# FFN phase: which hidden-pair operands stay in SBUF between the input and output projections, and the order in which pairs are produced

A Trainium2 kernel in Tile, reviewed for correctness before it was run.

## The reference

~~~python
import math
import jax, jax.numpy as jnp
from jax import lax
import numpy as np
D_MODEL = 1024
BATCH = 1
SEQ = 1024
DEPTH = 1
EPS = 1e-6
N_BRANCH = 3
BRANCH_W = D_MODEL // 2
SSM_GROUP = 16
SSM_GROUPS = BRANCH_W // SSM_GROUP
SSM_STATE = 64
DT_MIN = 1e-3
DT_MAX = 1e-1
HEAD_DIM = 64
ATT_HEADS = BRANCH_W // HEAD_DIM
DILATED_PATTERNS = ((128, 1), (512, 4), (2048, 16))
N_PAT = len(DILATED_PATTERNS)
ATT_BLOCK = 128
ATT_SCALE = HEAD_DIM ** -0.5
CONV_WIDTH = 31
D_FF = -(-(8 * D_MODEL) // (3 * 256)) * 256
COL_U = BRANCH_W
COL_Q = N_PAT * BRANCH_W
COL_KV = BRANCH_W
COL_CONV = 2 * BRANCH_W
COL_GATE = N_BRANCH * D_MODEL
SPLIT_POINTS = (COL_U,
                COL_U + COL_Q,
                COL_U + COL_Q + COL_KV,
                COL_U + COL_Q + 2 * COL_KV,
                COL_U + COL_Q + 2 * COL_KV + COL_CONV)
IN_COLS = SPLIT_POINTS[-1] + COL_GATE
kernel_name = 'hybrid_s5_dilated_attn_conformer_conv_block'
def rms_norm(x, g):
    xf = x.astype(jnp.float32)
    y = xf * lax.rsqrt(jnp.mean(xf * xf, axis=-1, keepdims=True) + EPS)
    return (y * g.astype(jnp.float32)).astype(x.dtype)
def _complex_affine_combine(e1, e2):
    a1r, a1i, b1r, b1i = e1
    a2r, a2i, b2r, b2i = e2
    return (a1r * a2r - a1i * a2i,
            a1r * a2i + a1i * a2r,
            a2r * b1r - a2i * b1i + b2r,
            a2r * b1i + a2i * b1r + b2i)
def s5_branch(u, lam_re, lam_im, log_dt, b_re, b_im, c_re, c_im, d_skip, w_glu):
    bsz, seq, _ = u.shape
    f32 = jnp.float32
    uf = u.astype(f32).reshape(bsz, seq, SSM_GROUPS, SSM_GROUP)
    lam_re = lam_re.astype(f32)
    lam_im = lam_im.astype(f32)
    dt = jnp.exp(log_dt.astype(f32))[:, None]
    mag = jnp.exp(lam_re * dt)
    ab_re = mag * jnp.cos(lam_im * dt)
    ab_im = mag * jnp.sin(lam_im * dt)
    nr, ni = ab_re - 1.0, ab_im
    den = lam_re * lam_re + lam_im * lam_im
    z_re = ((nr * lam_re + ni * lam_im) / den)[..., None]
    z_im = ((ni * lam_re - nr * lam_im) / den)[..., None]
    b_re = b_re.astype(f32)
    b_im = b_im.astype(f32)
    bb_re = z_re * b_re - z_im * b_im
    bb_im = z_re * b_im + z_im * b_re
    bu_re = jnp.einsum('blgh,gph->blgp', uf, bb_re)
    bu_im = jnp.einsum('blgh,gph->blgp', uf, bb_im)
    a_re = jnp.broadcast_to(ab_re, (1, seq, SSM_GROUPS, SSM_STATE))
    a_im = jnp.broadcast_to(ab_im, (1, seq, SSM_GROUPS, SSM_STATE))
    _, _, s_re, s_im = lax.associative_scan(
        _complex_affine_combine, (a_re, a_im, bu_re, bu_im), axis=1)
    y = (jnp.einsum('blgp,ghp->blgh', s_re, c_re.astype(f32))
         - jnp.einsum('blgp,ghp->blgh', s_im, c_im.astype(f32)))
    y = y.reshape(bsz, seq, BRANCH_W) + d_skip.astype(f32) * uf.reshape(bsz, seq, BRANCH_W)
    y = jax.nn.gelu(y).astype(u.dtype)
    z = y @ w_glu
    return z[..., :D_MODEL] * jax.nn.sigmoid(z[..., D_MODEL:])
def _dilated_group(q, k, v, window, dilation):
    bsz, seq, nh, hd = q.shape
    ls = seq // dilation
    nb = -(-ls // ATT_BLOCK)
    lp = nb * ATT_BLOCK
    w_sub = window // dilation
    def to_sub(t):
        t = t.reshape(bsz, ls, dilation, nh, hd).transpose(0, 2, 3, 1, 4)
        t = jnp.pad(t, ((0, 0), (0, 0), (0, 0), (0, lp - ls), (0, 0)))
        return t.reshape(bsz, dilation, nh, nb, ATT_BLOCK, hd)
    def with_prev(t):
        prev = jnp.pad(t, ((0, 0), (0, 0), (0, 0), (1, 0), (0, 0), (0, 0)))[:, :, :, :-1]
        return jnp.concatenate([prev, t], axis=4)
    qb = to_sub(q)
    kc = with_prev(to_sub(k))
    vc = with_prev(to_sub(v))
    s = jnp.einsum('bdhnqe,bdhnke->bdhnqk', qb, kc).astype(jnp.float32) * ATT_SCALE
    qi = jnp.arange(ATT_BLOCK)[:, None]
    kj = jnp.arange(2 * ATT_BLOCK)[None, :]
    dist = qi - kj + ATT_BLOCK
    kpos = jnp.arange(nb)[:, None, None] * ATT_BLOCK + kj[None] - ATT_BLOCK
    valid = (dist >= 0) & (dist <= w_sub) & (kpos >= 0)
    s = jnp.where(valid, s, -jnp.inf)
    m = jnp.max(s, axis=-1, keepdims=True)
    p = jnp.exp(s - m)
    den = jnp.sum(p, axis=-1, keepdims=True)
    o = jnp.einsum('bdhnqk,bdhnke->bdhnqe', p, vc.astype(jnp.float32)) / den
    lse = (m + jnp.log(den))[..., 0]
    o = o.reshape(bsz, dilation, nh, lp, hd)[:, :, :, :ls]
    o = o.transpose(0, 3, 1, 2, 4).reshape(bsz, seq, nh, hd)
    lse = lse.reshape(bsz, dilation, nh, lp)[:, :, :, :ls]
    lse = lse.transpose(0, 3, 1, 2).reshape(bsz, seq, nh)
    return o, lse
def dilated_attention(q, k, v):
    outs, lses = [], []
    for p_idx, (window, dilation) in enumerate(DILATED_PATTERNS):
        o, lse = _dilated_group(q[:, :, p_idx], k, v, window, dilation)
        outs.append(o)
        lses.append(lse)
    wts = jax.nn.softmax(jnp.stack(lses, axis=0), axis=0)
    return jnp.sum(wts[..., None] * jnp.stack(outs, axis=0), axis=0)
def conformer_conv(cv, conv_w, conv_b, ln_g, ln_b, w_pw2):
    a, g = jnp.split(cv, 2, axis=-1)
    h = a * jax.nn.sigmoid(g)
    h = lax.conv_general_dilated(
        h, conv_w[:, None, :], window_strides=(1,),
        padding=[(CONV_WIDTH - 1, 0)],
        dimension_numbers=('NWC', 'WIO', 'NWC'),
        feature_group_count=BRANCH_W) + conv_b
    hf = h.astype(jnp.float32)
    mu = jnp.mean(hf, axis=-1, keepdims=True)
    var = jnp.mean(jnp.square(hf - mu), axis=-1, keepdims=True)
    hn = (hf - mu) * lax.rsqrt(var + EPS) * ln_g.astype(jnp.float32) + ln_b.astype(jnp.float32)
    h = jax.nn.silu(hn).astype(cv.dtype)
    return h @ w_pw2
def setup_inputs(seed: int = 0) -> dict:
    key = jax.random.key(seed)
    ks = jax.random.split(key, 24)
    f32 = jnp.float32
    def nrm(k, shape, scale):
        return jax.random.normal(k, shape, f32) * scale
    lam_im_base = jnp.pi * jnp.arange(SSM_STATE, dtype=f32)
    return {
        'x': nrm(ks[0], (BATCH, SEQ, D_MODEL), 1.0),
        'norm1_g': 1.0 + nrm(ks[1], (DEPTH, D_MODEL), 0.05),
        'w_in': nrm(ks[2], (DEPTH, D_MODEL, IN_COLS), D_MODEL ** -0.5),
        'b_gate': nrm(ks[3], (DEPTH, COL_GATE), 0.02),
        'ssm_lambda_re': -0.5 + nrm(ks[4], (DEPTH, SSM_GROUPS, SSM_STATE), 0.01),
        'ssm_lambda_im': lam_im_base + nrm(ks[5], (DEPTH, SSM_GROUPS, SSM_STATE), 0.01),
        'ssm_log_dt': jax.random.uniform(ks[6], (DEPTH, SSM_GROUPS), f32,
                                         math.log(DT_MIN), math.log(DT_MAX)),
        'ssm_b_re': nrm(ks[7], (DEPTH, SSM_GROUPS, SSM_STATE, SSM_GROUP), (2 * SSM_GROUP) ** -0.5),
        'ssm_b_im': nrm(ks[8], (DEPTH, SSM_GROUPS, SSM_STATE, SSM_GROUP), (2 * SSM_GROUP) ** -0.5),
        'ssm_c_re': nrm(ks[9], (DEPTH, SSM_GROUPS, SSM_GROUP, SSM_STATE), SSM_STATE ** -0.25),
        'ssm_c_im': nrm(ks[10], (DEPTH, SSM_GROUPS, SSM_GROUP, SSM_STATE), SSM_STATE ** -0.25),
        'ssm_d': nrm(ks[11], (DEPTH, BRANCH_W), 1.0),
        'w_ssm_glu': nrm(ks[12], (DEPTH, BRANCH_W, 2 * D_MODEL), BRANCH_W ** -0.5),
        'w_att_up': nrm(ks[13], (DEPTH, BRANCH_W, D_MODEL), BRANCH_W ** -0.5),
        'conv_w': nrm(ks[14], (DEPTH, CONV_WIDTH, BRANCH_W), CONV_WIDTH ** -0.5),
        'conv_b': nrm(ks[15], (DEPTH, BRANCH_W), 0.02),
        'conv_ln_g': 1.0 + nrm(ks[16], (DEPTH, BRANCH_W), 0.05),
        'conv_ln_b': nrm(ks[17], (DEPTH, BRANCH_W), 0.02),
        'w_conv_pw2': nrm(ks[18], (DEPTH, BRANCH_W, D_MODEL), BRANCH_W ** -0.5),
        'w_out': nrm(ks[19], (DEPTH, D_MODEL, D_MODEL), D_MODEL ** -0.5),
        'norm2_g': 1.0 + nrm(ks[20], (DEPTH, D_MODEL), 0.05),
        'w_ffn_in': nrm(ks[21], (DEPTH, D_MODEL, 2 * D_FF), D_MODEL ** -0.5),
        'w_ffn_out': nrm(ks[22], (DEPTH, D_FF, D_MODEL), D_FF ** -0.5),
        'final_g': 1.0 + nrm(ks[23], (D_MODEL,), 0.05),
    }
def reference(x, norm1_g, w_in, b_gate, ssm_lambda_re, ssm_lambda_im, ssm_log_dt,
              ssm_b_re, ssm_b_im, ssm_c_re, ssm_c_im, ssm_d, w_ssm_glu, w_att_up,
              conv_w, conv_b, conv_ln_g, conv_ln_b, w_conv_pw2, w_out,
              norm2_g, w_ffn_in, w_ffn_out, final_g):
    bsz, seq, _ = x.shape
    for l in range(DEPTH):
        h = rms_norm(x, norm1_g[l])
        proj = h @ w_in[l]
        u, q, k, v, cv, g = jnp.split(proj, SPLIT_POINTS, axis=-1)
        y_s = s5_branch(u, ssm_lambda_re[l], ssm_lambda_im[l], ssm_log_dt[l],
                        ssm_b_re[l], ssm_b_im[l], ssm_c_re[l], ssm_c_im[l],
                        ssm_d[l], w_ssm_glu[l])
        q = q.reshape(bsz, seq, N_PAT, ATT_HEADS, HEAD_DIM)
        k = k.reshape(bsz, seq, ATT_HEADS, HEAD_DIM)
        v = v.reshape(bsz, seq, ATT_HEADS, HEAD_DIM)
        o = dilated_attention(q, k, v).astype(x.dtype).reshape(bsz, seq, BRANCH_W)
        y_a = o @ w_att_up[l]
        y_c = conformer_conv(cv, conv_w[l], conv_b[l], conv_ln_g[l], conv_ln_b[l], w_conv_pw2[l])
        gate = jax.nn.sigmoid((g + b_gate[l]).astype(jnp.float32)).astype(x.dtype)
        gate = gate.reshape(bsz, seq, N_BRANCH, D_MODEL)
        merged = gate[:, :, 0] * y_s + gate[:, :, 1] * y_a + gate[:, :, 2] * y_c
        x = x + merged @ w_out[l]
        h = rms_norm(x, norm2_g[l])
        z = h @ w_ffn_in[l]
        x = x + (jax.nn.silu(z[..., :D_FF]) * z[..., D_FF:]) @ w_ffn_out[l]
    return rms_norm(x, final_g)
_drawn_inputs = setup_inputs
def setup_inputs(seed=0):
    import zlib
    import numpy as np
    out = dict(_drawn_inputs(seed))
    spreads = {}
    factors = {'b_gate': 8.0,
     'ssm_lambda_re': 200.0,
     'conv_b': 4.196,
     'conv_ln_g': 2.803,
     'conv_ln_b': 8.0,
     'ssm_lambda_im': 35.0,
     'ssm_log_dt': 37.312,
     'ssm_b_re': 48.296,
     'ssm_b_im': 48.656,
     'ssm_c_re': 48.368,
     'ssm_c_im': 48.168}
    for name, (base, spread) in spreads.items():
        noise = np.random.default_rng([zlib.crc32(name.encode()), seed]).standard_normal(out[name].shape)
        drawn = base * np.exp(spread * noise) if base else spread * noise
        out[name] = __import__('jax').numpy.asarray(drawn.astype(out[name].dtype))
    for name, factor in factors.items():
        out[name] = (out[name] * factor).astype(out[name].dtype)
    return out
~~~

## The kernel before

This version passed the check below.

Parts that the change does not touch are left out, as marked.

~~~python
import math
from contextlib import ExitStack, nullcontext
import numpy as np
import concourse.bass as bass
import concourse.tile as tile
from concourse import mybir
F32 = mybir.dt.float32
F32R = mybir.dt.float32r
AF = mybir.ActivationFunctionType
ALU = mybir.AluOpType
PSUM = bass.MemoryType.PSUM
DRAM = bass.MemoryType.DRAM
P = 128
T = 1024
D = 1024
KD = D // P
BW = 512
KB = BW // P
HP = 4
DFF = 2816
NFF = DFF // P
NPR = NFF // 2
GROUPS = ((0, 1, 2), (3, 4, 5), (6, 7, 8), (9, 10))
AHEAD = 3
GAHEAD = 4
TAPS = 31
EPS = 1e-6
BIG = 1e30
NJ = 2
L = 8
NC = T // L
C_N1, C_N2, C_FG, C_BG, C_CB, C_LG, C_LB, C_DS, NVEC = 0, 8, 16, 24, 48, 52, 56, 60, 64
S_LR, S_LI, S_DT, S_BR, S_BI, S_CR, S_CI = 0, 16, 32, 48, 304, 560, 816
NSSM = 1072
K_ID, K_EYE, K_M0, K_M1, K_SEL = 0, 128, 144, 400, 1040
NCON = 1552
PI2 = 2 * math.pi
CW1 = 6.28125
CW2 = float(np.float32(math.floor((PI2 - CW1) * 2**21) / 2**21))
CW3 = float(np.float32(PI2 - CW1 - CW2))
MAGIC = 12582912.0
LN2 = (0.693359375, -2.12194440e-4)
HALVES = (slice(0, 512), slice(512, 1024))
QUARTERS = tuple(slice(256 * q, 256 * q + 256) for q in range(4))
KEEP = 4
PRODUCTS = (1, 5, 2, 6, 4, 3, 7)
BANK = {1: "u", 6: "u", 7: "u", 5: "y", 3: "y", 2: "v", 4: "z"}
def constants():
    con = np.zeros((P, NCON), np.float32)
    con[:, K_ID:K_ID + P] = np.eye(P)
    q = np.arange(P)[:, None]
    k = np.arange(2 * P)[None]
    s = 2 * (np.arange(P) % 64) + np.arange(P) // 64
    con[:, K_M0:K_M0 + 2 * P] = np.where((k >= q) & (k - P <= q), 0.0, BIG)
    for par in range(2):
        at = K_M1 + par * 320
        for kap in range(2):
            d = (2 * s[:, None] + par) - (2 * np.arange(P)[None] + kap)
            con[:, at + kap * P:at + (kap + 1) * P] = np.where((d >= 0) & (d <= 128), 0.0, BIG)
        con[:, at + 2 * P:at + 320] = np.where(q % 64 >= np.arange(64)[None], 0.0, BIG)
    for j in range(2):
        for u in range(2):
            con[4 * u + 2 * j + np.arange(P) // 64, K_SEL + (2 * j + u) * P + np.arange(P)] = 1.0
    con[np.arange(P), K_EYE + np.arange(P) % 16] = 1.0
    return con
def perm(z):
    return z.rearrange("p (i b a r) -> p r a b i", b=2, a=2, r=4)
class Body:
    def __init__(self, tc, ins, out):
        self.tc, self.nc, self.i, self.out = tc, tc.nc, ins, out
        nc = tc.nc
        self.V, self.A, self.G, self.PE = nc.vector, nc.scalar, nc.gpsimd, nc.tensor
        self.ahead = []
        self.bufs = {"wraw": 2, "whi": 3, "wlo": 3, "t2": 4, "g": 4, "s": 2, "pt": 1, "pv": 1}
    def psum(self, tag="g", shape=(P, 512), name="ps"):
        return self.pp.tile(list(shape), F32, tag=tag, name=name, bufs=self.bufs[tag])
    def wtile(self, tag, n, dt=F32):
        return self.wp.tile([P, 4, P], dt, tag=tag, name=tag, bufs=self.bufs[tag])[:, :n, :]
    def weights(self, src, n, eng=None):
        raw, hi, lo = self.wtile("wraw", n), self.wtile("whi", n, F32R), self.wtile("wlo", n, F32R)
        self.nc.sync.dma_start(out=raw, in_=src)
        eng.tensor_copy(hi, raw) if eng else self.A.activation(hi, raw, AF.Copy)
        self.G.tensor_tensor(out=lo, in0=raw, in1=hi.bitcast(F32), op=ALU.subtract)
        return hi, lo
    def split(self, src, hi, lo, eng):
        self.A.activation(hi, src, AF.Copy)
        eng.tensor_tensor(out=lo, in0=src, in1=hi.bitcast(F32), op=ALU.subtract)
    def wino(self, blocks, n, xc, after, banks=None, skip=(), only=PRODUCTS):
        V, PE = self.V, self.PE
        raw, left = {}, {}
        banks = {} if banks is None else banks
        sums = [p for p in only if p not in skip]
        def load(key):
            if key not in raw:
                raw[key] = self.wtile("wraw", n)
                self.nc.sync.dma_start(out=raw[key], in_=blocks[key])
            return raw[key]
        def total(p, a, b, op):
            left[p] = self.wtile("wsum", n)
            V.tensor_tensor(out=left[p], in0=a, in1=b, op=op)
            return left[p]
        for p in sums:
            if p in (1, 2, 4):
                left[p] = load({1: 11, 2: 12, 4: 22}[p])
            elif p == 5:
                total(5, load(21), load(22), ALU.add)
            elif p == 6:
                total(6, left[5], load(11), ALU.subtract)
                total(7, load(11), load(21), ALU.subtract)
            elif p == 3:
                total(3, load(12), left[6], ALU.subtract)
            hi, lo = self.wtile("whi", n, F32R), self.wtile("wlo", n, F32R)
            self.split(left[p], hi, lo, self.G)
            b = BANK[p]
            first = b not in banks
            if first:
                banks[b] = self.psum()
            o = banks[b]
            for k, (xh, xl) in enumerate(xc[p]):
                PE.matmul(o, hi[:, k, :], xh, start=first and k == 0, stop=False, skip_group_check=not first)
                PE.matmul(o, hi[:, k, :], xl, start=False, stop=False, skip_group_check=not first)
            for k, (xh, xl) in enumerate(xc[p]):
                self.mm = PE.matmul(o, lo[:, k, :], xh, start=False, stop=k == n - 1, skip_group_check=not first).ins
            after[p](banks)
        return banks
    def right_sides(self, b11, b12, b21, b22, put):
        V = self.V
        put(1, b11)
        V.tensor_tensor(out=b11, in0=b12, in1=b11, op=ALU.subtract)
        put(5, b11)
        put(2, b21)
        V.tensor_tensor(out=b11, in0=b22, in1=b11, op=ALU.subtract)
        put(6, b11)
        V.tensor_tensor(out=b21, in0=b21, in1=b11, op=ALU.subtract)
        put(4, b21)
        put(3, b22)
        V.tensor_tensor(out=b12, in0=b22, in1=b12, op=ALU.subtract)
        put(7, b12)
    def gemm(self, src, xh, xl, cols=HALVES):
        return self.gemms([src], xh, xl, cols)[0]
    def gemms(self, srcs, xh, xl, cols=HALVES):
        n = srcs[0].shape[1]
        ps = [[self.psum()[:, 0:t.stop - t.start] for t in cols] for _ in srcs]
        for k0 in range(0, n, 4):
            m = min(4, n - k0)
            for p, src in zip(ps, srcs):
                hi, lo = self.ahead.pop(0) if self.ahead else self.weights(src[:, k0:k0 + m, :], m)
                for o, t in zip(p, cols):
                    for k in range(m):
                        first, last = k0 + k == 0, k0 + k == n - 1
                        self.PE.matmul(o, hi[:, k, :], xh[k0 + k][:, t], start=first, stop=False)
                        self.PE.matmul(o, hi[:, k, :], xl[k0 + k][:, t], start=False, stop=False)
                        self.mm = self.PE.matmul(o, lo[:, k, :], xh[k0 + k][:, t], start=False, stop=last).ins
        return ps
    def rstd(self, parts, n, after=None, col=None):
        nb = parts[0].shape[1] // P
        queue = lambda: self.tc.issue_after(after) if after is not None else nullcontext()
        st = self.psum("s")
        with queue():
            for b in range(nb):
                for z in parts:
                    self.PE.matmul(st[:, b:b + 1], z[:, b * P:(b + 1) * P], self.ones[:, 0:1], start=z is parts[0], stop=z is parts[-1])
        sm = self.cp.tile([P, 4, 4], F32, tag="sm", name="sm", bufs=2)
        v, y, w = (sm[:, a, 0:nb] for a in range(3))
        self.V.tensor_scalar(out=v, in0=st[:, 0:nb], scalar1=1.0 / n, scalar2=EPS, op0=ALU.mult, op1=ALU.add)
        self.V.reciprocal(out=w, in_=v)
        self.A.activation(y, w, AF.Sqrt)
        self.V.scalar_tensor_tensor(out=w, in0=y, scalar=-0.5, in1=y, op0=ALU.mult, op1=ALU.mult)
        self.V.tensor_tensor(out=w, in0=w, in1=v, op=ALU.mult)
        self.V.scalar_tensor_tensor(out=y, in0=w, scalar=1.5, in1=y, op0=ALU.add, op1=ALU.mult)
        if col is not None:
            self.V.tensor_copy(col, y)
        bc = self.psum("s")
# ... lines 174 to 177 left out
    def fill(self, pool, n):
        pool.tile([P, n // 4], F32, name="fill")
    def vec(self, c, n=1):
        return self.vecs[:, c:c + n]
    def run(self):
        tc, nc, V, A, G, PE = self.tc, self.nc, self.V, self.A, self.G, self.PE
        with ExitStack() as st:
            enter = st.enter_context
            self.cp = enter(tc.tile_pool(name="const", bufs=1))
            self.dp = enter(tc.tile_pool(name="dram", bufs=1, space=DRAM))
            early = ExitStack()
            self.wp = early.enter_context(tc.tile_pool(name="w", bufs=1))
            self.pp = early.enter_context(tc.tile_pool(name="ps", bufs=1, space=PSUM))
            self.consts()
            pool = lambda name, side="left": tc.tile_pool(name=name, bufs=1, side=side, reuse_waits="tile")
            right = ExitStack()
            with pool("s5c") as self.sc, pool("h") as self.hp:
# ... lines 195 to 215 left out
                with pool("gt") as self.gp, pool("br") as self.bp:
                    self.mg = [self.mp.tile([P, T], F32, tag="mg", name=f"mg{m}", bufs=KD + 1) for m in range(KD)]
# ... lines 218 to 232 left out
            self.pp = enter(tc.tile_pool(name="ps2", bufs=1, space=PSUM, reuse_waits="tile"))
# ... lines 234 to 239 left out
    def consts(self):
        nc, cp, V, G = self.nc, self.cp, self.V, self.G
        self.vecs = cp.tile([P, NVEC], F32, name="vecs")
        self.ones = cp.tile([P, P], F32, name="ones")
        V.memset(self.ones, 1.0)
        warm = cp.tile([P, 1], F32, name="warm")
        self.A.activation(warm, self.ones[:, 0:1], AF.Tanh)
        self.con = con = cp.tile([P, P + 16], F32, name="con")
        self.ident = con[:, 0:P]
        self.eye = con[:, P:P + 16]
        self.tmp = lambda shape, name="t2", dt=F32: self.wp.tile(shape, dt, tag="t2", name=name, bufs=self.bufs["t2"])
    def norm1(self):
        nc, V, A, G, PE = self.nc, self.V, self.A, self.G, self.PE
        with self.tc.tile_pool(name="xin", bufs=1, reuse_waits="tile") as xp:
            xs = [xp.tile([P, T], F32, name=f"x{k}") for k in range(KD)]
# ... lines 255 to 266 left out
            ss = [xp.tile([P, 512], F32, name=f"ss{h}") for h in range(2)]
            self.hh = [self.hp.tile([P, T], F32R, name=f"hh{k}") for k in range(KD)]
            self.hl = [self.hp.tile([P, T], F32R, name=f"hl{k}") for k in range(KD)]
# ... lines 270 to 284 left out
            self.hbg = self.cp.tile([P, 24], F32, name="hbg")
            V.tensor_scalar(out=self.hbg, in0=self.vec(C_BG, 24), scalar1=0.5, scalar2=None, op0=ALU.mult)
            self.rb = self.hp.tile([P, T], F32, name="rb")
            self.rcol = self.sc.tile([P, KD], F32, name="rcol")
            for h, t in enumerate(HALVES):
                A.activation(self.rb[:, t], self.rstd([ss[h]], D, col=self.rcol[:, 4 * h:4 * h + 4]), AF.Copy)
    def att_setup(self):
        self.hcw = self.ap3.tile([P, 4 * TAPS], F32, name="hcw")
        self.nc.sync.dma_start(out=self.hcw, in_=self.i["vecs"][:, NVEC:])
        self.V.tensor_scalar(out=self.hcw, in0=self.hcw, scalar1=0.5, scalar2=None, op0=ALU.mult)
        msk = self.ap2.tile([P, 896], F32, name="msk")
# ... lines 296 to 298 left out
        sel = self.ap5.tile([P, T], F32, tag="kn", name="selw", bufs=2)[0:8, 0:512]
        self.nc.sync.dma_start(out=sel, in_=self.i["con"][0:8, K_SEL:K_SEL + 512])
        self.sel = self.ap4.tile([8, 4, P], F32R, name="sel")
        self.V.tensor_copy(self.sel.rearrange("p a b -> p (a b)"), sel)
        self.stat = self.ap4.tile([P, 2, 8, 2, 4], F32, name="stat")
        self.n0, self.n1 = {}, {}
        self.od = [self.dp.tile([P, T], F32, name=f"od{p}") for p in range(HP)]
    def project_v(self):
        self.vd = self.dp.tile([T, BW], F32, name="vd")
# ... lines 308 to 321 left out
    def project(self, hp):
        A, V, G, PE = self.A, self.V, self.G, self.PE
        win = self.i["win"]
        v = self.ap5.tile([P, 2, 8, P], F32, tag="v", name="v", bufs=2)
# ... lines 326 to 330 left out
        kn = self.ap5.tile([P, T], F32, tag="kn", name="kn", bufs=2)
        q0 = self.ap1.tile([P, T], F32, tag="q0", name="q0")
# ... lines 333 to 337 left out
        for a in (1, 2):
            q = self.ap2.tile([P, 4, 2, 2, 64], F32, tag=f"q{a}", name=f"q{a}")
# ... lines 340 to 344 left out
    def soft(self, s, mask, c0, c1, pt, a, nm, den):
        w = self.ap2.tile([P, 320], F32, tag="sp", name="sp", bufs=2)
# ... lines 347 to 349 left out
    def turn(self, pt, kts):
# ... lines 351 to 354 left out
        w = self.ap2.tile([P, 2, 2, P], F32, tag="ptT", name="ptT", bufs=2)
# ... lines 356 to 362 left out
    def attend0(self, hp):
        v, kn, q0 = self.qkv[:3]
        vn = v[:, 0]
        PE = self.PE
        n0 = self.n0[hp] = self.ap4.tile([P, T], F32, tag="n0", name="n0", bufs=2)
        for b in range(8):
            c0 = 128 if b == 0 else 0
            pt = self.ap2.tile([P, 2, 320], F32, tag="p", name="p", bufs=2)
# ... lines 371 to 386 left out
    def attend1(self, hp):
        v, kn, _, q1, q2 = self.qkv
        vp = v[:, 1]
        PE = self.PE
        kp = self.ap2.tile([P, 8, P], F32, tag="kp", name="kp")
        classes = lambda z: z.rearrange("p (i a r) -> p r a i", a=2, r=4)
        self.V.tensor_copy(kp.rearrange("p (r a) i -> p r a i", r=4), classes(kn))
        n1 = self.n1[hp] = self.ap4.tile([P, T], F32, tag="n1", name="n1", bufs=2)
        for j in range(8):
            r4, par = j // 2, j % 2
            pt = self.ap2.tile([P, 2, 320], F32, tag="p", name="p", bufs=2)
# ... lines 398 to 420 left out
    def merge(self, half):
        A, V, G, PE = self.A, self.V, self.G, self.PE
        r1 = self.ap3.tile([8, T], F32, tag="r1", name="r1")
# ... lines 424 to 433 left out
        e = self.ap4.tile([P, 8, 2, 4], F32, tag="e", name="e")
        m = self.ap4.tile([P, 8, 4], F32, tag="em", name="em")
        d = self.ap4.tile([P, 2, 8, 4], F32, tag="ed", name="ed")
# ... lines 437 to 446 left out
        rh, rl = (self.ap4.tile([8, T], F32R, tag=f"r{z}", name=f"r{z}") for z in "hl")
# ... lines 448 to 462 left out
    def conv_in(self, ct):
        A, V = self.A, self.V
        if ct == 0:
            self.cx = {}
            self.cd = [self.dp.tile([P, T], F32, name=f"cd{c}") for c in range(KB)]
        win = self.i["win"]
        pa, pg = self.gemms([win[24 + ct], win[28 + ct]], self.hh, self.hl)
        cx = self.cx[ct] = self.ap3.tile([P, TAPS - 1 + T], F32, tag="cx", name="cx", bufs=2)
# ... lines 471 to 479 left out
    def conv(self, ct):
        V = self.V
        cx = self.cx[ct]
        cy = self.ap3.tile([P, T], F32, tag="cy", name="cy", bufs=2)
# ... lines 484 to 489 left out
    def conv_norm(self):
        A, V, G, PE = self.A, self.V, self.G, self.PE
        self.acts = self.act_tiles()
        for h in range(2):
            t = slice(512 * h, 512 * h + 512)
            cy = [self.vp.tile([P, 512], F32, tag="cn", name="cn", bufs=8) for _ in range(KB)]
            for ct in range(KB):
                self.nc.sync.dma_start(out=cy[ct], in_=self.cd[ct][:, t])
            ss = self.vp.tile([P, 512], F32, tag="css", name="css", bufs=2)
# ... lines 499 to 503 left out
            ss = self.vp.tile([P, 512], F32, tag="css", name="css", bufs=2)
# ... lines 505 to 523 left out
    def project_u(self):
        self.ud = self.dp.tile([BW, L, NC], F32, name="ud")
        self.yd = self.dp.tile([BW, L, NC], F32, name="yd")
        self.kd = self.dp.tile([32, 16, P], F32, name="kd")
        for ct in range(KB):
            if ct % 2:
                w = self.ap5.tile([P, L, NC], F32, tag="kn", name="uw", bufs=2)
            else:
                w = self.ap5.tile([P, 2, L, NC], F32, tag="v", name="uw", bufs=2)[:, 0]
            for h, ps in enumerate(self.gemm(self.i["win"][ct], self.hh, self.hl)):
                order = lambda z: z.rearrange("p (c t) -> p t c", t=L)
                self.V.tensor_tensor(out=w[:, :, 64 * h:64 * h + 64], in0=order(ps), in1=order(self.rb[:, 512 * h:512 * h + 512]), op=ALU.mult)
            self.nc.sync.dma_start(out=self.ud[ct * P:(ct + 1) * P], in_=w)
    def reduce_angle(self, a, w, n):
        V = self.V
# ... lines 539 to 543 left out
    def exp(self, o, x, w, wi):
        V = self.V
# ... lines 546 to 559 left out
    def s5_params(self):
        V, A, G, PE, sp = self.V, self.A, self.G, self.PE, self.sp
        prm = sp.tile([P, S_CR], F32, name="prm")
        cri = self.sc.tile([P, 512], F32, name="cri")
# ... lines 564 to 566 left out
        sm = sp.tile([P, 12, 16], F32, name="s5sm")
# ... lines 568 to 571 left out
        ew = sp.tile([P, 3, 2, 16], F32, name="ew")
        ei = sp.tile([P, 2, 16], mybir.dt.int32, name="ei")
# ... lines 574 to 578 left out
        mr = self.sc.tile([P, 2, 16], F32, name="mr")
        self.exp(mr, ew[:, 2], ew[:, 0], (ei, ew[:, 1]))
        mag, rho = mr[:, 0], mr[:, 1]
        aa = sp.tile([P, 2, 8, 16], F32, tag="tab", name="ang")
# ... lines 583 to 589 left out
        cs = self.sc.tile([P, 2, 7, 16], F32, name="cs")
        c1 = sp.tile([P, 2, 16], F32, name="c1")
# ... lines 592 to 597 left out
        pw = self.sc.tile([P, 2, 9, 16], F32, name="pw")
# ... lines 599 to 624 left out
        bb = self.sc.tile([P, 2, 16, 16], F32, name="bb")
        tb = sp.tile([P, 16, 16], F32, tag="zw", name="tb")
# ... lines 627 to 636 left out
    def s5(self):
# ... lines 638 to 641 left out
        NG = 2 * NJ
# ... lines 643 to 648 left out
        for e in range(16 // NJ):
            js = slice(e * NJ, (e + 1) * NJ)
            ca = sp.tile([P, 2, NJ, 9, 16], F32, tag="ca", name="ca")
            w = sp.tile([P, NJ, 9, 16], F32, tag="caw", name="caw")
# ... lines 653 to 661 left out
            hs = sp.tile([P, NG, P], F32, tag="hs", name="hs")
# ... lines 663 to 666 left out
            gm = sp.tile([P, 2, NJ, 8, 16], F32, tag="gm", name="gm")
            gw = sp.tile([P, NJ, 8, 16], F32, tag="gw", name="gw")
# ... lines 669 to 677 left out
            gt = sp.tile([P, NJ, 2, P], F32, tag="gt", name="gt")
# ... lines 679 to 683 left out
            bd = sp.tile([P, 2, NJ, 32], F32, tag="bd", name="bd")
# ... lines 685 to 694 left out
            km = sp.tile([P, P], F32, tag="km", name="km")
# ... lines 696 to 700 left out
            tm = sp.tile([P, NG, P], F32, tag="tm", name="tm")
# ... lines 702 to 705 left out
            ug = sp.tile([P, NG, NC], F32, tag="ug", name="ug")
# ... lines 707 to 716 left out
            tab = sp.tile([P, 2, NJ, NC], F32, tag="tab", name="tab")
            z = sp.tile([P, 2, NJ, NC], F32, tag="z", name="z")
            w = sp.tile([P, NJ, NC], F32, tag="zw", name="zw")
# ... lines 720 to 739 left out
            rc = sp.tile([P, NJ, NC], F32, tag="rc", name="rc")
# ... lines 741 to 746 left out
            es = sp.tile([P, NG, NC], F32, tag="es", name="es")
# ... lines 748 to 750 left out
            x1 = sp.tile([P, NJ, NC], F32, tag="x1", name="x1")[:, :, 0:NC - 1]
# ... lines 752 to 758 left out
            yg = sp.tile([P, NG, NC], F32, tag="yg", name="yg")
# ... lines 760 to 767 left out
    def gate(self, m, b, t=None):
        if t is None:
            t = self.gp.tile([P, T], F32, tag="gate", name="gate", bufs=2)
# ... lines 771 to 775 left out
    def act_tiles(self):
        return ([self.bp.tile([P, T], F32R, tag=f"ah{k}", name=f"ah{k}") for k in range(KB)],
                [self.bp.tile([P, T], F32R, tag=f"al{k}", name=f"al{k}") for k in range(KB)])
# ... lines 779 to 799 left out
                self.V.scalar_tensor_tensor(out=f, in0=gt[:, t], scalar=1.0, in1=ps, op0=ALU.add, op1=ALU.mult)
                self.G.tensor_tensor(out=self.mg[m][:, t], in0=self.mg[m][:, t], in1=f, op=ALU.add)
    def branch_s(self):
        ah, al = self.act_tiles()
        for k in range(KB):
            h3, l3 = (z.rearrange("p (c t) -> p t c", t=L) for z in (ah[k], al[k]))
            for t in (0, 4):
                y = self.tmp([P, 4, NC])
                self.nc.sync.dma_start(out=y, in_=self.yd[k * P:(k + 1) * P, t:t + 4, :])
                self.A.activation(h3[:, t:t + 4], y, AF.Copy)
                self.V.tensor_tensor(out=l3[:, t:t + 4], in0=y, in1=h3[:, t:t + 4].bitcast(F32), op=ALU.subtract)
        self.mh, self.ml = [], []
        for m in range(KD):
            gt = self.gate(m, 0)
            pa = self.gemm(self.i["wglu"][m], ah, al)
            pb = self.gemm(self.i["wglu"][8 + m], ah, al)
            mh = self.mp.tile([P, T], F32R, tag="mg", name=f"mh{m}", bufs=KD + 1)
            ml = self.lp.tile([P, T], F32R, name=f"ml{m}")
            for h in range(2):
                t = slice(512 * h, 512 * h + 512)
                f = self.tmp([P, 512])
                self.A.activation(f, pb[h], AF.Tanh, scale=0.5)
                self.V.scalar_tensor_tensor(out=f, in0=f, scalar=1.0, in1=pa[h], op0=ALU.add, op1=ALU.mult)
                self.V.scalar_tensor_tensor(out=f, in0=gt[:, t], scalar=1.0, in1=f, op0=ALU.add, op1=ALU.mult)
                self.V.scalar_tensor_tensor(out=f, in0=f, scalar=0.5, in1=self.mg[m][:, t], op0=ALU.mult, op1=ALU.add)
                self.A.activation(mh[:, t], f, AF.Copy, scale=0.5)
                self.V.scalar_tensor_tensor(out=ml[:, t], in0=f, scalar=0.5, in1=mh[:, t].bitcast(F32), op0=ALU.mult, op1=ALU.subtract)
            self.mh.append(mh)
            self.ml.append(ml)
    def slot(self, side="l", name="slot", dt=F32R):
        return (self.lp2 if side == "l" else self.rp2).tile([P, 2, 512], dt, tag=side, name=name, bufs=self.bufs[side])
    def out_proj(self):
        V = self.V
        self.xd = self.dp.tile([KD, P, 2, 512], F32, name="xd")
        self.ad = self.dp.tile([NPR, 8, P, 2, 512], F32, name="ad")
        self.squares = []
        self.h2 = {}
        self.x1 = [self.slot("l", "xa", F32) for _ in range(KD)]
        self.ss = self.slot("l", "ss", F32)
        for h, m0 in ((h, m0) for h in range(2) for m0 in (0, 4)):
            for m, (ps,) in enumerate(self.gemms([self.i["wout"][m0 + m] for m in range(4)], self.mh, self.ml, (HALVES[h],)), m0):
                if h == 0:
                    self.nc.sync.dma_start(out=self.x1[m], in_=self.i["xt"][m].rearrange("p (h t) -> p h t", h=2))
                x1 = self.x1[m][:, h]
                V.tensor_tensor(out=x1, in0=ps, in1=x1, op=ALU.add)
                self.nc.sync.dma_start(out=self.xd[m, :, h], in_=x1)
                self.sumsq(m, h)
            if m0 == 0 and h == 1:
                self.norm2(0)
    def norm2(self, h):
        V = self.V
        bc = self.rstd(self.squares.pop(0), D, self.mm)
        x1, half = self.x1, KD // 2
        def scale(k):
            V.scalar_tensor_tensor(out=x1[k][:, h], in0=x1[k][:, h], scalar=self.vec(C_N2 + k), in1=bc, op0=ALU.mult, op1=ALU.mult)
        def put(p, src, side, eng):
            z = self.slot(side, f"f{p}")
            self.split(src, z[:, 0], z[:, 1], eng)
            self.h2.setdefault(p, []).append((z[:, 0], z[:, 1]))
        if h == 0:
            for k in range(KD):
                scale(k)
                put(1 if k < half else 2, x1[k][:, 0], "l", self.G if k % 2 else V)
            return
        b = [[x1[k][:, 0], x1[k][:, 1], x1[k + half][:, 0], x1[k + half][:, 1]] for k in range(half)]
        for k, (b11, b12, b21, b22) in enumerate(b):
            scale(k)
            V.tensor_tensor(out=b11, in0=b12, in1=b11, op=ALU.subtract)
            put(5, b11, "r", self.G)
            scale(k + half)
            V.tensor_tensor(out=b11, in0=b22, in1=b11, op=ALU.subtract)
            put(6, b11, "r", self.G)
        for b11, b12, b21, b22 in b:
            V.tensor_tensor(out=b21, in0=b21, in1=b11, op=ALU.subtract)
            put(4, b21, "r", V)
        for k, (b11, b12, b21, b22) in enumerate(b):
            put(3, b22, "r", self.G if k % 2 else V)
        for k, (b11, b12, b21, b22) in enumerate(b):
            V.tensor_tensor(out=b12, in0=b22, in1=b12, op=ALU.subtract)
            put(7, b12, "r", self.G if k % 2 else V)
    def sumsq(self, m, h, t=None):
        c = slice(0, 512) if t is None else t
        n = c.stop - c.start
        x, ss = self.x1[m][:, h, c], self.ss[:, h, c]
        if m == 0:
            self.A.activation(ss, x, AF.Square)
            return
        sq = self.tmp([P, 512], "sq")[:, 0:n]
        self.A.activation(sq, x, AF.Square)
        if m == KD - 1:
            self.squares.append([ss, sq])
        else:
            self.V.tensor_tensor(out=ss, in0=ss, in1=sq, op=ALU.add)
    def ffn_in(self, j, banks=None, only=PRODUCTS, skip=(), kept=None):
        A, V = self.A, self.V
        wa, wb, half = self.i["wffi"][j], self.i["wffi"][NFF + j], KD // 2
        blocks = {11: wa[:, :half], 12: wa[:, half:], 21: wb[:, :half], 22: wb[:, half:]}
        r = {} if kept is None else kept
        def copy(key, b):
            def f(banks):
                r[key] = self.tmp([P, 512], key)
                A.activation(r[key], banks[b], AF.Copy)
            return f
        def silu(x):
            w = self.tmp([P, 512])
            A.activation(w, x, AF.Tanh, scale=0.5)
            V.scalar_tensor_tensor(out=x, in0=w, scalar=1.0, in1=x, op0=ALU.add, op1=ALU.mult)
        def add(key, b, then=None):
            def f(banks):
                V.tensor_tensor(out=r[key], in0=banks[b], in1=r[key], op=ALU.add)
                if then:
                    then(r[key])
            return f
        def end(banks):
            for x, key in (("m", "z"), ("n", "y")):
                add(key, "u")(banks)
                o = self.wp.tile([P, 512], F32, tag="ct", name="ct", bufs=self.bufs["ct"])
                V.scalar_tensor_tensor(out=o, in0=r[key], scalar=0.5, in1=r[x], op0=ALU.mult, op1=ALU.mult)
                self.act.setdefault(j, []).append(o)
        after = {1: copy("m", "u"), 5: copy("y", "y"), 2: add("m", "v", silu), 6: copy("n", "u"), 4: copy("z", "z"),
                 3: add("n", "y", silu), 7: end}
        return self.wino(blocks, half, self.h2, after, banks, skip, only), r
    def sides(self, p):
        def put(q, src):
            z = self.slot("l", f"g{q}")
            self.split(src, z[:, 0], z[:, 1], self.V)
            if p == 0:
                self.first[q] = z
            else:
                self.nc.sync.dma_start(out=self.ad[p, q], in_=z.bitcast(F32))
        (b11, b12), (b21, b22) = self.act.pop(p), self.act.pop(p + NPR)
        if p in GROUPS[-1]:
            put(0, b12)
        self.right_sides(b11, b12, b21, b22, put)
    def load_sides(self, group, products):
        xc = {}
        for q in products:
            for p in group:
                if p == 0:
                    z = self.first[q]
                else:
                    z = self.slot("l" if p % 4 == 0 or (p % 4 == 3 and q == 1) else "r", f"g{q}")
                    self.nc.sync.dma_start(out=z.bitcast(F32), in_=self.ad[p, q])
                xc.setdefault(q, []).append((z[:, 0], z[:, 1]))
        return xc
    def ffn(self):
        self.act, self.first = {}, {}
        order = [j for p in range(NPR) for j in (p, p + NPR)]
        begun = {}
        for j in order[:AHEAD]:
            begun[j] = self.ffn_in(j, only=(1, 2))
            if j == order[0]:
                self.norm2(1)
        for n, j in enumerate(order):
            banks, kept = begun.get(j, (None, None))
            self.ffn_in(j, banks, skip=(1, 2) if banks else (), kept=kept)
            if n % 2:
                self.sides(j - NPR)
        self.x1 = [self.slot("l", "xa", F32) for _ in range(KD)]
        self.ss = self.slot("l", "ss", F32)
        for group in GROUPS:
            last = group is GROUPS[-1]
            xc = self.load_sides(group, PRODUCTS)
            n, p0 = len(group), group[0]
            for m in range(0, KD - KEEP if last else KD, 2):
                if p0 == 0:
                    for mm in (m, m + 1):
                        self.nc.sync.dma_start(out=self.x1[mm], in_=self.xd[mm])
                self.ffn_out(m, p0, n, xc)
                if last:
                    for mm in (m, m + 1):
                        for h in range(2):
                            self.sumsq(mm, h)
        self.tail(p0, n, xc, self.load_sides(group, (0,))[0])
    def ffn_out(self, m, p0, n, xc):
        V, A, G = self.V, self.A, self.G
        w = self.i["wffo"]
        blocks = {10 * (i + 1) + k + 1: w[m + i][:, p0 + NPR * k:p0 + NPR * k + n] for i in range(2) for k in range(2)}
        x11, x12, x21, x22 = (self.x1[m + i][:, h] for i in range(2) for h in range(2))
        def add(x, b):
            V.tensor_tensor(out=x, in0=b, in1=x, op=ALU.add)
        def aside(x, b):
            c = self.tmp([P, 512])
            A.activation(c, b, AF.Copy)
            G.tensor_tensor(out=x, in0=x, in1=c, op=ALU.add)
        def end(banks):
            add(x21, banks["u"])
            aside(x22, banks["u"])
        after = {1: lambda b: add(x11, b["u"]), 5: lambda b: aside(x22, b["y"]), 2: lambda b: add(x11, b["v"]), 6: lambda b: add(x12, b["u"]),
                 4: lambda b: add(x21, b["z"]), 3: lambda b: add(x12, b["y"]), 7: end}
        self.wino(blocks, n, xc, after)
    def tail(self, p0, n, xc, b12):
        V, w = self.V, self.i["wffo"]
        halves = ([*xc[1], *xc[2]], [*b12, *xc[3]])
        kept = []
        for m in range(KD - KEEP, KD):
            raw = self.wp.tile([P, 4, P], F32, tag="wraw", name="wraw", bufs=self.bufs["wraw"])
            for k in range(2):
                self.nc.sync.dma_start(out=raw[:, n * k:n * k + n], in_=w[m][:, p0 + NPR * k:p0 + NPR * k + n])
            z = self.slot("r", "wk")
            hi, lo = (z[:, a].rearrange("p (k c) -> p k c", k=4) for a in range(2))
            self.split(raw, hi, lo, self.G)
            kept.append((hi, lo))
        for h, t in ((0, slice(0, 512)), (1, slice(0, 256)), (1, slice(256, 512))):
            for m, (hi, lo) in enumerate(kept, KD - KEEP):
                ps = self.psum()[:, 0:t.stop - t.start]
                for k, (xh, xl) in enumerate(halves[h]):
                    self.PE.matmul(ps, hi[:, k, :], xh[:, t], start=k == 0, stop=False)
                    self.PE.matmul(ps, hi[:, k, :], xl[:, t], start=False, stop=False)
                    self.mm = self.PE.matmul(ps, lo[:, k, :], xh[:, t], start=False, stop=k == 2 * n - 1).ins
                x = self.x1[m][:, h, t]
                V.tensor_tensor(out=x, in0=ps, in1=x, op=ALU.add)
                self.sumsq(m, h, t)
                if m == KD - KEEP and (h, t.start) != (0, 0):
                    self.final_norm(0 if t.start == 0 else 1, slice(0, 512) if t.start == 0 else slice(0, 256), self.mm)
        self.final_norm(1, slice(256, 512))
    def final_norm(self, h, t, after=None):
        n = t.stop - t.start
        bc = self.rstd(self.squares.pop(0), D, after)
        q = 1024 // n
        c = slice(512 * h + t.start, 512 * h + t.stop)
        for m in range(0, KD, q):
            o = self.slot("l", "o", F32).rearrange("p a n -> p (a n)").rearrange("p (q n) -> p q n", q=q)
            for j in range(q):
                self.V.scalar_tensor_tensor(out=o[:, j, :], in0=self.x1[m + j][:, h, t], scalar=self.vec(C_FG + m + j), in1=bc,
                                            op0=ALU.mult, op1=ALU.mult)
            (self.nc.scalar if m // q % 2 else self.nc.sync).dma_start(out=self.out[m:m + q, :, c].rearrange("m p t -> p m t"), in_=o)
def layout(inputs):
    g = {k: np.asarray(v) for k, v in inputs.items()}
    units = lambda w: np.ascontiguousarray(w.reshape(w.shape[0] // P, P, w.shape[1] // P, P).transpose(2, 1, 0, 3))
    cols = lambda v: v.reshape(-1, P).T
    a = {"xt": np.ascontiguousarray(g["x"][0].T).reshape(KD, P, T)}
    a["win"] = units(g["w_in"][0])
    a["wglu"] = units(g["w_ssm_glu"][0])
    a["watt"] = units(g["w_att_up"][0])
    a["wpw2"] = units(g["w_conv_pw2"][0])
    a["wout"] = units(g["w_out"][0])
    a["wffi"] = units(g["w_ffn_in"][0])
    a["wffo"] = units(g["w_ffn_out"][0])
    cw = g["conv_w"][0].reshape(TAPS, KB, P).transpose(2, 1, 0).reshape(P, KB * TAPS)
    a["vecs"] = np.ascontiguousarray(np.concatenate(
        [cols(g["norm1_g"][0]), cols(g["norm2_g"][0]), cols(g["final_g"]), cols(g["b_gate"][0]), cols(g["conv_b"][0]),
         cols(g["conv_ln_g"][0]), cols(g["conv_ln_b"][0]), cols(g["ssm_d"][0]), cw], axis=1))
    pj = lambda v: v.reshape(16, 2, 64, -1).transpose(1, 2, 0, 3).reshape(P, -1)
    a["ssm"] = np.ascontiguousarray(np.concatenate(
        [pj(g["ssm_lambda_re"][0]), pj(g["ssm_lambda_im"][0]), pj(np.repeat(g["ssm_log_dt"][0][:, None], 64, axis=1)),
         pj(g["ssm_b_re"][0]), pj(g["ssm_b_im"][0]), pj(g["ssm_c_re"][0].transpose(0, 2, 1)), pj(g["ssm_c_im"][0].transpose(0, 2, 1))], axis=1))
    a["con"] = constants()
    return a
def build(arrays):
    import concourse.bacc as bacc
    nc = bacc.Bacc("TRN2", target_bir_lowering=False, num_devices=1)
    ins = {k: nc.dram_tensor(f"in_{k}", v.shape, mybir.dt.from_np(v.dtype), kind="ExternalInput").ap() for k, v in arrays.items()}
    out = nc.dram_tensor("out_t", (KD, P, T), F32, kind="ExternalOutput").ap()
    with tile.TileContext(nc) as tc:
        Body(tc, ins, out).run()
    return nc
def kernel(**inputs):
    from concourse.bass_utils import run_bass_kernel_spmd
    arrays = layout(inputs)
    nc = build(arrays)
    r = run_bass_kernel_spmd(nc, [{f"in_{k}": v for k, v in arrays.items()}], core_ids=[0])
    got = r.results[0]["out_t"]
    return np.ascontiguousarray(np.asarray(got).reshape(D, T).T).reshape(1, T, D)
~~~

## The change

The seven split right-hand operands of hidden pair 2 are kept in SBUF alongside those of pair 0, so they no longer go out to `self.ad` and come back. Pair 2 is produced last, when the input projection has finished with its own operands. The first output group `(0, 1, 2)` then reloads only pair 1. That frees seven "r" slots, so the operands of the next group can be prefetched earlier.

~~~diff
--- before.py
+++ after.py
@@ -42,8 +42,9 @@
 LN2 = (0.693359375, -2.12194440e-4)
 HALVES = (slice(0, 512), slice(512, 1024))
 QUARTERS = tuple(slice(256 * q, 256 * q + 256) for q in range(4))
 KEEP = 4
+KEPT = (0, 2)
 PRODUCTS = (1, 5, 2, 6, 4, 3, 7)
 BANK = {1: "u", 6: "u", 7: "u", 5: "y", 3: "y", 2: "v", 4: "z"}
 def constants():
     con = np.zeros((P, NCON), np.float32)
@@ -922,10 +923,10 @@
     def sides(self, p):
         def put(q, src):
             z = self.slot("l", f"g{q}")
             self.split(src, z[:, 0], z[:, 1], self.V)
-            if p == 0:
-                self.first[q] = z
+            if p in KEPT:
+                self.first[p, q] = z
             else:
                 self.nc.sync.dma_start(out=self.ad[p, q], in_=z.bitcast(F32))
         (b11, b12), (b21, b22) = self.act.pop(p), self.act.pop(p + NPR)
         if p in GROUPS[-1]:
@@ -934,18 +935,18 @@
     def load_sides(self, group, products):
         xc = {}
         for q in products:
             for p in group:
-                if p == 0:
-                    z = self.first[q]
+                if p in KEPT:
+                    z = self.first[p, q]
                 else:
                     z = self.slot("l" if p % 4 == 0 or (p % 4 == 3 and q == 1) else "r", f"g{q}")
                     self.nc.sync.dma_start(out=z.bitcast(F32), in_=self.ad[p, q])
                 xc.setdefault(q, []).append((z[:, 0], z[:, 1]))
         return xc
     def ffn(self):
         self.act, self.first = {}, {}
-        order = [j for p in range(NPR) for j in (p, p + NPR)]
+        order = [j for p in (KEPT[0], *(p for p in range(NPR) if p not in KEPT), KEPT[1]) for j in (p, p + NPR)]
         begun = {}
         for j in order[:AHEAD]:
             begun[j] = self.ffn_in(j, only=(1, 2))
             if j == order[0]:
~~~

## The check

The check is the build for the chip, then a run in the instruction-level simulator with its race detector on. The run must end, and the outputs must be finite and agree with the reference within bounds. The ways it can end:

A. it passes
B. a data race: two accesses to the same memory (SBUF, PSUM or DRAM) that nothing orders, a PSUM bank conflict among them
C. a semaphore race: a wait that different increments can meet, or an increment or clear that is not ordered with a wait and can change what the wait sees
D. deadlock or hang: instructions wait on each other for ever, whether the build finds the cycle, the simulator stops, or the run times out
E. NaN or inf turns up in an output or on the way
F. wrong values: finite, but they differ from the reference by more than the check allows
G. a read of memory that was never written or still holds another tile's data, or an access out of bounds
H. the build refuses the kernel: no space, an operand or instruction that the hardware rules do not allow, or a check of the builder such as low-precision accumulation
I. the chip stops the program with an error

## The review, before the run

**Pair order and keys: safe.** `order` becomes pairs 0, 1, 3, …, 10, 2, each followed by `p + NPR`. Odd `n` therefore still gives `self.sides(j - NPR)` with both halves in `self.act`. `order[:AHEAD]` is still 0, 11, 1, so the early products and `norm2(1)` do not move.

**Kept and reloaded data: safe.** `self.first[p, q]` is written for all seven products of pairs 0 and 2 and read with the same keys. Neither pair is in `GROUPS[-1]`, so product 0 is never requested for them. `ad[2]` is neither written nor read. Every other `ad[p, q]` is stored before its load, and the framework orders the two through the DRAM tile.

**Numerics: safe.** The kept tiles hold the same hi/lo bits that the DRAM round trip returned. The order inside each group is unchanged.

**"r" slots: safe.** `norm2(1)` needs 20 at once (five products by four blocks). The last group needs 14 + 2 + 4 = 20. Group 0 now takes 7 and group 1 takes 13, again 20.

**"l" slots: the doubtful resource.** The count is in lines not shown, and the diff does not raise it.
- `out_proj` with `norm2(0)` needs 8 `x1` + 1 `ss` + 8 operands = 17.
- During the input projection, 8 operands + 7 kept leaves 2 rotating slots if the count is 17.
- Old group 0 needed 7 kept + 8 `x1` = 15.
- New group 0 wants 7 + 7 + 8 = 22. `ss` is first written only in the last group, so it does not count here.

**Can the pool hold 22?** The Trainium skill's SBUF page gives about 208 KiB usable per partition. A slot is 4 KiB, so 22 + 20 slots take 168 KiB. In code order the weight pool has up to 4 `wraw`, 3 `wsum`, 7 `t2` and 4 `ct` live at once, with at least one each of `whi` and `wlo`, at 2 KiB each. That is 40 KiB before constants or any double buffering. The sum exceeds the space, so the pool likely cannot have 22. The tightly fitted sizes elsewhere suggest 17.

**Trace at 17.** Fourteen slots are kept, so only `x1[0]`, `x1[1]` and `x1[2]` get one. A kept slot is released only after its last reader, which is the `m = 6` matmul of its product.
- `m = 2`: `x21` and `x22` are in `x1[3]`, which has no slot. `add(x21, b["z"])` and `add(x21, banks["u"])` cannot run, so 2 PSUM banks stay held.
- `m = 4`: neither `x1[4]` nor `x1[5]` has a slot. Banks u, v and z wait for their adds. Bank y cannot be released before `add(x12, b["y"])`, which needs `x1[4]`. That is 4 more banks.
- `m = 6`: product 1 needs a seventh "g" bank before any kept slot is released.

PSUM has 8 banks, shared between "g" and "s". With 6 and 2, nothing can move: `x1[3]` waits for a kept slot, the kept slot for the `m = 6` matmul, the matmul for a bank, and the bank for `x1[3]`. The build would find this cycle.

**What could rescue it.** Seven "g" banks would let the `m = 6` product 1 run ahead, provided `whi` and `wlo` have a third buffer beside the held tiles of `m = 4` products 6 and 7. That frees two slots and starts a chain. An "l" count of 18 fits `x1[3]`, frees the two `m = 2` banks and also escapes. Both depend on hidden sizes and on deep reordering by the scheduler.

**Races and uninitialised reads.** Slot reuse is ordered by tile releases, and no manual semaphore changes. `right_sides` and `split` are untouched.

**Least trust:** `self.first[p, q] = z` for the second kept pair, against the eight `self.x1` slots requested right after it.

A 0.38, B 0.01, C 0.01, D 0.55, E 0.01, F 0.01, G 0.01, H 0.02, I 0.00

Forecast: D

## The result

The version deadlocked.

~~~text
DeadlockException: Deadlock detected!
Tile xa_13600 (needed by I-13746, InstDMACopy from kernel.py::968) is waiting for a slot of tag 'l' of pool 'left' (bufs=17); all of that tag's slots are held by g1_10211, g1_13572, g2_10218, g2_13579, g3_10229, g3_13590, g4_10226, g4_13587, g5_10215, g5_13576, g6_10222, g6_13583, g7_10233, g7_13594, xa_13597, xa_13598, xa_13599.
Tile g1_14654 (needed by I-14655, InstDMACopy from kernel.py::943) is waiting for a slot of tag 'r' of pool 'right' (bufs=20); all of that tag's slots are held by g1_13606, g1_14124, g2_13610, g2_14132, g2_14136, g3_13616, g3_14150, g3_14154, g4_13614, g4_14144, g4_14148, g5_13608, g5_14126, g5_14130, g6_13612, g6_14138, g6_14142, g7_13618, g7_14156, g7_14160.
Tile wsum_14087 (needed by I-14088, InstTensorTensor from kernel.py::101) is waiting for a slot of tag 'wsum' (without tag= or offset=, a tile's tag is its name) of pool 'w2' (bufs=3); all of that tag's slots are held by wsum_14018, wsum_14054, wsum_14056.
Tile whi_14020 (needed by I-14022, InstActivation from kernel.py::87) is waiting for a slot of tag 'whi' (without tag= or offset=, a tile's tag is its name) of pool 'w2' (bufs=4); all of that tag's slots are held by whi_13933, whi_13964, whi_13978, whi_13999.
Tile ps_14003 (needed by I-14004, InstMatmult from kernel.py::121) is waiting for a slot of tag 'g' of pool 'ps2' (bufs=6); all of that tag's slots are held by ps_13753, ps_13826, ps_13878, ps_13899, ps_13918, ps_13951.
Tile wraw_14285 (needed by I-14286, InstDMACopy from kernel.py::97) is waiting for a slot of tag 'wraw' (without tag= or offset=, a tile's tag is its name) of pool 'w2' (bufs=6); all of that tag's slots are held by wraw_14016, wraw_14037, wraw_14162, wraw_14179, wraw_14181, wraw_14202.
If the tiles on a line above must be live at the same time, raise bufs= for their tag or give some of them another tag.
  line 1061, in kernel: nc = build(arrays)
  line 1055, in build: with tile.TileContext(nc) as tc:
~~~

## The repair

A later version passed the same check. Against the failing version:

~~~diff
--- before.py
+++ after.py
@@ -916,19 +916,19 @@
                 add(key, "u")(banks)
                 o = self.wp.tile([P, 512], F32, tag="ct", name="ct", bufs=self.bufs["ct"])
                 V.scalar_tensor_tensor(out=o, in0=r[key], scalar=0.5, in1=r[x], op0=ALU.mult, op1=ALU.mult)
                 self.act.setdefault(j, []).append(o)
         after = {1: copy("m", "u"), 5: copy("y", "y"), 2: add("m", "v", silu), 6: copy("n", "u"), 4: copy("z", "z"),
                  3: add("n", "y", silu), 7: end}
         return self.wino(blocks, half, self.h2, after, banks, skip, only), r
     def sides(self, p):
         def put(q, src):
-            z = self.slot("l", f"g{q}")
+            z = self.slot("r" if p == KEPT[1] and q > 1 else "l", f"g{q}")
             self.split(src, z[:, 0], z[:, 1], self.V)
             if p in KEPT:
                 self.first[p, q] = z
             else:
                 self.nc.sync.dma_start(out=self.ad[p, q], in_=z.bitcast(F32))
         (b11, b12), (b21, b22) = self.act.pop(p), self.act.pop(p + NPR)
         if p in GROUPS[-1]:
             put(0, b12)
         self.right_sides(b11, b12, b21, b22, put)
~~~

## Why

**The cause.** Before the change only pair 0 stayed on chip. Pair 2 went through `self.ad` and was reloaded by `load_sides`, whose rule `"l" if p % 4 == 0 or (p % 4 == 3 and q == 1) else "r"` put all seven of its operands in "r". With `KEPT = (0, 2)` and `if p in KEPT:`, the tile that `sides` wrote is kept instead. That tile always comes from `z = self.slot("l", f"g{q}")`. Keeping pair 2 therefore also moved seven long-lived slots from "r" to "l".

**The arithmetic for "l" in group 0.** Before the change, 7 kept + 8 `x1` = 15 of 17. After it, 14 kept + 8 `x1` = 22 of 17. The message shows exactly this: two each of g1 to g7, plus `xa_13597`, `xa_13598` and `xa_13599`.

**Code order.** `sides(0)` and `sides(2)` write the kept tiles first. The eight `x1` tiles are created one after another, so `xa_13600` is `x1[3]`, loaded at `m = 2`. A kept tile is read at every `m` of group 0, so its last reader is the matmul of its product at `m = 6`. The holders come before the waiter, but their release comes after it. The load can only succeed if work from `m = 6` runs ahead of it.

**Why it cannot.** Called from `ffn_out`, `wino` takes four "g" banks per call, in the order u, y, v, z. `ps_13753`, `ps_13878` and `ps_14003` are 125 apart, and `ps_13826` and `ps_13951` each lie 73 after a u bank. The first u bank follows I-13746 closely, so these are the calls for `m = 2`, `m = 4` and `m = 6`.
- `m = 2` holds u and z. Both need adds into `x21`, which is in `x1[3]`.
- `m = 4` holds u, y, v and z. They need adds into `x1[4]` and `x1[5]`, which queue for "l" slots behind `x1[3]`.
- `ps_14003` is the u bank of `m = 6`, and "g" has 6 buffers.

The cycle is: `x1[3]` waits for a kept slot; the kept slots wait for the matmuls at `m = 6`; those wait for a bank; two of the banks wait for `x1[3]`. The "r" waiter is a later `load_sides` copy. The `wsum` and `whi` waiters fit products of the same `m = 6` call. The `wraw` waiter is later still.

**The repair.** The one changed line is `z = self.slot("r" if p == KEPT[1] and q > 1 else "l", f"g{q}")`. It moves six of pair 2's seven operands to "r".
- "l" then needs 7 + 1 + 8 = 16 of 17, so every `x1` tile has a slot without waiting for a kept one.
- "r" needs 6 for pair 2 and 7 for pair 1, which is 13 of 20. The twenty `norm2(1)` tiles have their last readers in `ffn_in`, before `sides(2)` in the code, so they can be released.

This removes the cycle; it does not merely quiet the check. The kept dictionary, the reload test and the new `order` are unchanged in the passing version, so they are not at fault.

**Not settled.** `whi_13964` counts out to product 3 of `m = 4` and is still held. The evidence does not say why its matmuls had not finished, and the cycle does not need it. Whether more "l" buffers would fit is not shown (not run).

## On a chip

Nothing reaches the chip, because the build stops with the exception. The waits are real and not a checker's artefact: forced onto the chip with these slot counts, the program would be an unsatisfiable set of waits, which the Trainium skill's "Debugging Trainium Hangs" page names as a cause of hangs. No chip run is shown.

## The review in hindsight

The review forecast D and gave the cause. The deciding step was to size "l" without seeing its count: 8 `x1` + 1 `ss` + 8 operands from `out_proj` gave 17, against "New group 0 wants 7 + 7 + 8 = 22". It then asked where a kept slot is released and followed the `m` trips up to that point. Its bank trace, two held by `m = 2`, four by `m = 4`, and `m = 6` short of a seventh, matches the message bank for bank, and the guess of 6 "g" banks was right.

It did not say why the load on "l" grew. Pair 2's reload used to go to "r" by the `p % 4` rule, while `sides` writes only to "l". Comparing those two lines would also have pointed to the repair.

Its condition for escape, a third `whi` buffer beside products 6 and 7 of `m = 4`, overlooked product 3, whose `whi_13964` the message shows still held. This did not affect the forecast.

## What to carry to other kernels

When a change keeps a tile on chip instead of storing and reloading it, check which tag the original write uses, because the reload may have drawn its slot from another. Recount that tag over the whole time the kept tile lives, with everything first written before its last reader. If the sum exceeds `bufs`, find the releases in code order: a waiter that comes before the release of every slot of its tag can proceed only if later work runs ahead of it, so count the PSUM banks and the other tags' slots that this work needs too.
